# A change to a kernel

A Trainium2 kernel in Tile for eight cores. Each change is traced through the code before it is run; then its result is given, and at the end why.

## The inputs

From the reference program:

~~~python
D_MODEL = 1024
BATCH = 1
SEQ = 128
DEPTH = 1
DEC_BATCH = 1
DEC_SEQ = 2048
PAST_LEN = 128
GRID_W = 64
EPS = 1e-6
A_WIDTH = D_MODEL // 2
A_HEADS = 4
A_DV = A_WIDTH // A_HEADS
A_KWIDTH = A_WIDTH // 2
A_DK = A_KWIDTH // A_HEADS
A_RANK = 16
A_TAU = 16.0
A_CHUNK = 64
B_WIDTH = D_MODEL // 4
B_KSIZE = 31
C_WIDTH = D_MODEL // 4
C_HEADS = 4
C_HEAD_DIM = C_WIDTH // C_HEADS
C_CHUNK = 128
MIX_WIDTH = A_WIDTH + B_WIDTH + C_WIDTH
D_FF = 4 * D_MODEL
N_MOD = 6
IN_SPLITS = (
    A_KWIDTH,
    2 * A_KWIDTH,
    2 * A_KWIDTH + A_WIDTH,
    2 * A_KWIDTH + 2 * A_WIDTH,
    2 * A_KWIDTH + 2 * A_WIDTH + 2 * A_RANK,
    2 * A_KWIDTH + 2 * A_WIDTH + 2 * A_RANK + 2 * B_WIDTH,
)
IN_WIDTH = 2 * A_KWIDTH + 2 * A_WIDTH + 2 * A_RANK + 2 * B_WIDTH + 2 * C_WIDTH
kernel_name = "hybrid_gla_conformer_gmlp_diffusion_step"
_drawn_inputs = setup_float32
def setup_float32(seed: int = 0) -> dict:
    key = jax.random.key(0)
    ks = jax.random.split(key, 32)
    f32 = jnp.float32
    L = DEPTH
    def nrm(k, shape, scale):
        return jax.random.normal(k, shape, f32) * scale
    return {
        "x_prompt": nrm(ks[0], (BATCH, SEQ, D_MODEL), 1.0),
        "x_sample": nrm(ks[1], (DEC_BATCH, DEC_SEQ, D_MODEL), 1.0),
        "c": nrm(ks[2], (DEC_BATCH, D_MODEL), 1.0),
        "state_gla": nrm(ks[3], (DEC_BATCH, DEPTH, 2, A_HEADS, A_DK, A_DV), 1.0),
        "c_ctx": nrm(ks[4], (D_MODEL,), 1.0),
        "w_mod": nrm(ks[5], (L, D_MODEL, N_MOD * D_MODEL), 0.5 * D_MODEL ** -0.5),
        "b_mod": nrm(ks[6], (L, N_MOD * D_MODEL), 0.05),
        "norm1_g": 1.0 + nrm(ks[7], (L, D_MODEL), 0.05),
        "w_in": nrm(ks[8], (L, D_MODEL, IN_WIDTH), D_MODEL ** -0.5),
        "w_a_gate": nrm(ks[9], (L, 2, A_RANK, A_KWIDTH), A_RANK ** -0.5),
        "b_a_gate": nrm(ks[10], (L, 2, A_KWIDTH), 0.5),
        "a_norm_g": 1.0 + nrm(ks[11], (L, A_DV), 0.05),
        "w_dw": nrm(ks[12], (L, B_KSIZE, 1, B_WIDTH), B_KSIZE ** -0.5),
        "b_ln_g": 1.0 + nrm(ks[13], (L, B_WIDTH), 0.05),
        "b_ln_b": nrm(ks[14], (L, B_WIDTH), 0.05),
        "c_ln_g": 1.0 + nrm(ks[15], (L, C_WIDTH), 0.05),
        "c_ln_b": nrm(ks[16], (L, C_WIDTH), 0.05),
        "w_s": nrm(ks[17], (L, C_HEADS, C_CHUNK, C_CHUNK), C_CHUNK ** -0.5),
        "b_s": 1.0 + nrm(ks[18], (L, C_HEADS, C_CHUNK), 0.1),
        "w_out": nrm(ks[19], (L, MIX_WIDTH, D_MODEL), MIX_WIDTH ** -0.5),
        "norm2_g": 1.0 + nrm(ks[20], (L, D_MODEL), 0.05),
        "w_ff1": nrm(ks[21], (L, D_MODEL, D_FF), D_MODEL ** -0.5),
        "w_ff2": nrm(ks[22], (L, D_FF, D_MODEL), D_FF ** -0.5),
        "final_g": 1.0 + nrm(ks[23], (D_MODEL,), 0.05),
    }
def setup_float32(seed=0):
    import zlib
    import numpy as np
    out = dict(_drawn_inputs(seed))
    spreads = {}
    factors = {'state_gla': 8.0,
     'a_norm_g': 6.779,
     'b_ln_g': 8.0,
     'b_ln_b': 8.0,
     'c_ln_g': 8.0,
     'c_ln_b': 8.0,
     'b_s': 5.139,
     'norm2_g': 4.658}
    for name, (base, spread) in spreads.items():
        noise = np.random.default_rng([zlib.crc32(name.encode()), seed]).standard_normal(out[name].shape)
        drawn = base * np.exp(spread * noise) if base else spread * noise
        out[name] = __import__('jax').numpy.asarray(drawn.astype(out[name].dtype))
    for name, factor in factors.items():
        out[name] = (out[name] * factor).astype(out[name].dtype)
    return out
def setup_inputs():
    return {k: jnp.asarray(v).astype(jnp.bfloat16) for k, v in setup_float32(0).items()}
~~~

## The kernel

This version passes the check below. Parts that the changes do not touch are left out, as marked.

~~~python
import concourse.bass as bass
from concourse import mybir
from concourse.replica_groups import get_cc_xor_peer_info
BF = mybir.dt.bfloat16
F32 = mybir.dt.float32
AF = mybir.ActivationFunctionType
ALU = mybir.AluOpType
EPS = 1e-6
NARM = 512
ALL = [list(range(8))]
def input_shard_spec():
    eight = ("core_a", "core_b", "hbm")
# ... lines 13 to 18 left out
def kernel(tc, ins, outs):
    nc = tc.nc
    PE, ACT, DVE, POOL, SP = nc.tensor, nc.scalar, nc.vector, nc.gpsimd, nc.sync
    y_prompt, y_sample, new_state = outs
    W_IN, W_OUT, W_F1 = 0, 41984, 41984 + 16384
    NOSYNC = mybir.DependencyInfo(mybir.DependencyClass.NoSync, mybir.DependencyReason.SCHED_ONLY)
    SYNC = mybir.DependencyInfo(mybir.DependencyClass.Sync, mybir.DependencyReason.DATA)
    def after(later, earlier, why):
        tc.add_manual_dep(later.ins, earlier.ins.name, SYNC, reason=why)
    with (
        tc.tile_pool(name="wp", bufs=1) as wp,
        tc.tile_pool(name="keep", bufs=1) as kp,
        tc.psum_pool(name="ps", bufs=8) as pp,
    ):
        def ps(shape, dtype=F32, name="ps"):
            return pp.tile(shape, dtype, name=name, tag="ps")
# ... lines 35 to 38 left out
        def mt(shape, dtype, name, bufs=None, tag=None):
            tag = tag or name
            return mp.tile(shape, dtype, name=name, tag=tag) if bufs is None else mp.tile(
                shape, dtype, name=name, tag=tag, bufs=bufs)
# ... lines 43 to 47 left out
        mhalf = kt([128, 1], F32, "mhalf")
# ... lines 49 to 51 left out
        gate, trig = [], []
        def load(out, in_):
            d = SP.dma_start(out=out, in_=in_)
            if len(stream) >= DEPTH:
                after(d, stream[-DEPTH], "at most two weight loads in flight")
            elif gate and len(stream):
                after(d, gate[0], "weights behind the first exchange")
            stream.append(d)
        ENG = mybir.EngineType
        order = tc.manual_schedule(engines={ENG.PE, ENG.Activation, ENG.DVE, ENG.SP})
        order.__enter__()
        zt = mt([128, 128], BF, "zt")
        DVE.memset(zt[:], 0.0)
        wg = mt([33, 512], BF, "wg")
# ... lines 66 to 73 stand in the diff
        wmod = ins["w_mod"][0]
        xsrc = ins["x_sample"]
        vkeys = ("c", "c_ctx", "b_mod", "norm1_g", "norm2_g", "final_g", "b_ln_g", "b_ln_b", "a_norm_g", "c_ln_g",
                 "c_ln_b")
        voff, vn_, off = {}, {}, 0
        for key in vkeys:
            voff[key] = off
            n = 1
            for d in ins[key].shape:
# ... lines 83 to 86 left out
        def vload(eng, key):
            src = ins[key]
            full = src[:] if len(src.shape) == 1 else src[:].flatten()
            o = voff[key]
            dst = vst[0][o:o + vn_[key], :] if o < 58 else vst[1][o - 58:o - 58 + vn_[key], :]
            eng.dma_start(out=dst, in_=full.rearrange("(r p) -> r p", p=128))
        ACT.dma_start(out=xs[0][:], in_=xsrc[0, 0:128, :])
        vload(SP, "c")
        vload(SP, "c_ctx")
        nc.scalar.preload_act_table_set("gelu_apprx_tanh_and_others")
# ... lines 97 to 106 stand in the diff
                           pattern=[[-1, 128]], channel_multiplier=1)
        def vec(key, i=0, n=1):
            return vT[:, voff[key] + i:voff[key] + i + n]
        warm = ps([128, 128])
        def keep_warm(n):
            for _ in range(n):
                PE.matmul(warm[:], zt[:], zt[:], start=True, stop=True)
        keep_warm(26)
        vT = kt([128, 83], F32, "vT")
        cps = ps([128, 2], BF)
        PE.transpose(cps[:], vst[0][0:2, :], ident[0:2, 0:2])
        cth = mt([128, 2], F32, "cth")
        ACT.activation(out=cth[:], in_=cps[:], func=AF.Tanh, scale=0.5)
        chalf = mt([128, 2], F32, "chalf")
        DVE.tensor_single_scalar(out=chalf[:], in_=cps[:], scalar=0.5, op=ALU.mult)
        scT = mt([128, 2], BF, "scT")
        DVE.scalar_tensor_tensor(out=scT[:], in0=cth[:], scalar=1.0, in1=chalf[:], op0=ALU.add, op1=ALU.mult)
        keep_warm(5)
        def modmm(wm, nch, warm_at=None):
            mps = ps([128, nch, 2])
            for i in range(nch):
                if i == warm_at:
# ... lines 129 to 139 stand in the diff
                trig.append(cc.last_trigger)
                cc.wait_inc(recv, inc, acquire=[every[:]])
            return every
# ... lines 143 to 149 stand in the diff
            return t
        ss = mt([128, 3, 2], F32, "ss")
        rs = mt([128, 3], F32, "rs")
        dg = []
        def queue(p):
            if trig:
                tc.add_manual_dep(p.ins, trig[-1].ins.name, NOSYNC, reason="in this order")
# ... lines 157 to 185 stand in the diff
                PE.matmul(xhp[i][k // 4][:, k % 4, :], xs[i][:, k * 128:(k + 1) * 128], dg[i][:], start=(k % 4 == 0),
                          stop=True, skip_group_check=True)
        def staged(i, m, copy):
# ... lines 189 to 196 stand in the diff
        normed(1)
        staged(1, 0, ACT.copy)
# ... lines 199 to 206 stand in the diff
                                 in1=vec("norm1_g", 0, 8).unsqueeze(1).to_broadcast([128, 2, 8]))
        win = ins["w_in"][0].rearrange("(k p) n -> p k n", p=128)
        groups = {"lr": (1536, 1568), "k": (256, 512), "v": (512, 1024), "q": (0, 256), "glu": (1568, 2080),
                  "uv": (2080, 2592), "g": (1024, 1536)}
        wi = {}
        o = W_IN
        for g, (a, b) in groups.items():
            kk = 8 if b - a <= 256 else 4
            wi[g] = []
            for h in range(8 // kk):
                t = wp.tile([128, kk, b - a], BF, name=f"wi_{g}{h}", offset=o)
# ... lines 218 to 224 left out
        def W(g, k, a, b):
            kk = wi[g][0].shape[1]
            return wi[g][k // kk][:, k % kk, a:b]
        load_win("lr")
        load_win("k")
        SP.dma_start(out=wg[0:16, 0:256], in_=ins["w_a_gate"][0, 0])
        SP.dma_start(out=wg[16:32, 256:512], in_=ins["w_a_gate"][0, 1])
        SP.dma_start(out=wg[32:33, :], in_=ins["b_a_gate"][:].flatten().rearrange("(o n) -> o n", o=1))
        load_win("v")
        wds = ins["w_dw"][0].rearrange("t o (g c) -> t (o g) c", c=32)
        for t in range(4):
            n = 8 if t < 3 else 7
            SP.dma_start(out=wdr[0:n, :, t, :], in_=wds[t::4])
        wsr = mt([128, 4, 128], BF, "wsr")
        SP.dma_start(out=wsr[:], in_=ins["w_s"][0].rearrange("h p q -> p h q"))
        bsb = mt([128, 2, 128], BF, "bsb")
        for g in range(2):
            SP.dma_start(out=bsb[g * 64:(g + 1) * 64], in_=ins["b_s"][0].rearrange("(ct g) p -> g ct p", g=2)[g]
# ... lines 243 to 249 stand in the diff
        for h in range(2):
            load(wm2[:, 2048 * h:2048 * h + 2048], wmod[:, 2048 + 2048 * h:4096 + 2048 * h])
# ... lines 252 to 265 stand in the diff
            base = W_F1 + j * 16384 if j < 3 else W_IN
            for q in range(4):
                t = wp.tile([128, 8, 256], BF, name=f"f1_{j}{q}", offset=base + q * 4096)
# ... lines 269 to 275 stand in the diff
                           pattern=[[1, 128]], channel_multiplier=-1)
        POOL.affine_select(out=msk[:, 1, :], in_=msk[:, 1, :], compare_op=ALU.is_ge, fill=0.0, base=0,
                           pattern=[[-1, 128]], channel_multiplier=1)
        half = mt([128, 2], BF, "half")
        POOL.memset(half[:], 1.0 / 16)
        POOL.affine_select(out=half[:, 0:1], in_=half[:, 0:1], compare_op=ALU.is_ge, fill=0.0, base=63,
                           pattern=[[0, 1]], channel_multiplier=-1)
        POOL.affine_select(out=half[:, 1:2], in_=half[:, 1:2], compare_op=ALU.is_ge, fill=0.0, base=-64,
                           pattern=[[0, 1]], channel_multiplier=1)
        lrT = mt([33, 384], BF, "lrT")
        POOL.memset(lrT[32:33, :], 1.0)
# ... lines 287 to 296 left out
        xcpad = mt([128, 2, 476], BF, "xcpad")
        POOL.memset(xcpad[:], 0.0)
        sfx = mt([128, 9, 4], F32, "sfx")
        POOL.memset(sfx[:], 1.0)
        cmpt = mt([128, 2, 15], F32, "cmpt")
# ... lines 302 to 334 stand in the diff
            for k in range(8):
# ... lines 336 to 352 stand in the diff
            ACT.activation(out=lx[:], in_=lx[:], func=AF.Exp, scale=-1.0)
            ACT.activation(out=lx[:], in_=lx[:], func=AF.Ln, bias=1.0)
            t = mt([128, 512], BF, f"la{c}")
            DVE.scalar_tensor_tensor(out=t[:], in0=lps[c][:], scalar=0.0, in1=lx[:], op0=ALU.min, op1=ALU.subtract)
            la.append(t)
# ... lines 358 to 364 stand in the diff
            t = mt([128, 512], BF, f"vN{c}")
# ... lines 366 to 372 stand in the diff
        bps = []
        def cumul(c):
            bp = ps([128, 4, 128])
            for zh in range(4):
                PE.matmul(bp[:, zh, :], la[c][:, zh * 128:(zh + 1) * 128], tri[:, zh // 2, :], start=True, stop=True)
            tp = tot[c // 2][:, c % 2]
            for zh in range(4):
                PE.matmul(tp[:, zh, :], la[c][:, zh * 128:(zh + 1) * 128], half[:], start=True, stop=True)
            bps.append(bp)
        kd = []
        def decayed_k(c):
            e = mt([128, 4, 128], BF, f"en{c}", tag=f"en{c % 2}")
# ... lines 385 to 392 stand in the diff
        ACT.activation(out=et[:, 0:2], in_=tot[0][:], func=AF.Exp)
        es = mt([128, 3, 4], F32, "es")
        for z in range(2):
# ... lines 396 to 401 left out
        def ends(c):
            ke = mt([128, 4, 128], BF, "ke", bufs=2)
# ... lines 404 to 407 left out
        def turned(ke, copy):
            kp_ = ps([128, 4, 128], BF)
            for zh in range(4):
                PE.transpose(kp_[:, zh, :], ke[:, zh, :], ident[:])
            kn = mt([128, 4, 128], BF, "kn", bufs=2)
            copy(out=kn[:], in_=kp_[:])
            return kn
        def sums(c, kn):
            kv = ps([128, 4, 128])
            for zh in range(4):
                for g in range(2):
                    h = 2 * (zh % 2) + g
                    PE.matmul(kv[g * 64:g * 64 + 64, zh, :], kn[:, zh, g * 64:g * 64 + 64],
                              vN[c][:, h * 128:(h + 1) * 128], start=True, stop=True)
# ... lines 422 to 440 stand in the diff
        msg = mt([128, 4, 129], BF, "msg")
        DVE.tensor_tensor(out=msg[:, :, 128], in0=D[:, 0, :], in1=D[:, 1, :], op=ALU.mult)
        buf = mt([128, 1536], F32, "buf", tag="xh")
# ... lines 444 to 446 left out
        for z in range(2):
            near, far = z, 1 - z
            ACT.copy(out=A0s[:, 2 * z:2 * z + 2, :], in_=kvs[near][:, 2 * z:2 * z + 2, :])
            for zh in range(2 * z, 2 * z + 2):
                DVE.scalar_tensor_tensor(out=msg[:, zh, 0:128], in0=A0s[:, zh, :], scalar=et[:, far, zh, 1 - z:2 - z],
                                         in1=kvs[far][:, zh, :], op0=ALU.mult, op1=ALU.add)
        evs = mt([128, 8, 516], BF, "evs")
        with tc.collective(replica_groups=ALL, shared_outs=[evs[:]], sems=1) as cc:
            (recv,) = cc.sems
            inc = cc.remote_dma_broadcast_einops(evs[:], msg[:].rearrange("p a b -> p (a b)"), remote_sem=recv,
                                                 repeat="R p f -> S p R f")
            cc.wait_inc(recv, inc, acquire=[evs[:]])
        mod32 = mt([128, 32], BF, "mod32")
        DVE.tensor_tensor(out=mod32[:], in0=ident[:, 0:32], in1=ident[:, 32:64], op=ALU.add)
        for g in range(2, 4):
            DVE.tensor_tensor(out=mod32[:], in0=mod32[:], in1=ident[:, 32 * g:32 * g + 32], op=ALU.add)
        cwp = ps([128, 8, 8])
        for g in range(8):
            PE.matmul(cwp[:, g, :], wdr[:, g].rearrange("q t c -> q (t c)"), ident[0:8, 0:8], start=True, stop=True)
        cw = mt([128, 8, 8], BF, "cw")
        DVE.tensor_single_scalar(out=cw[:], in_=cwp[:], scalar=0.5, op=ALU.mult)
        dgw = wp.tile([128, 8, 8, 32], BF, name="dgw", offset=W_F1 + 2 * 16384)
# ... lines 469 to 477 stand in the diff
            DVE.tensor_copy(out=es[:, 2, zz], in_=et[:, 2, zz, 1 - z])
        decayed_k(2)
        ke2 = ends(2)
        qd = []
        for c in range(3):
            ep = mt([128, 4, 128], BF, "ep", bufs=2)
# ... lines 484 to 486 left out
            tq = mt([128, 4, n], BF, f"qd{c}")
            for z in range(2):
                e = ep[:, 2 * z:2 * z + 2, bass.ds(pid * 16, 16)] if c == 2 else ep[:, 2 * z:2 * z + 2, :]
                DVE.tensor_tensor(out=tq[:, 2 * z:2 * z + 2, :], in0=e, in1=qT[:, :, q0:q0 + n], op=ALU.mult)
            qd.append(tq)
        eD = mt([128, 4], F32, "eD")
# ... lines 493 to 533 stand in the diff
        cen_d = mt([128, 128], BF, "cen_d")
        DVE.tensor_tensor(out=cen_d[:], in0=ident[:], in1=cen_o[:], op=ALU.add)
        wsT = mt([128, 4, 128], BF, "wsT", tag="wg")
        tp = ps([128, 4, 128], BF)
        for h in range(4):
            PE.transpose(tp[:, h, :], wsr[:, h, :], ident[:])
        ACT.copy(out=wsT[:], in_=tp[:])
        xT = kt([128, 8, 272], BF, "xT")
        raws = [ps([128, 4, 256], BF) for _ in range(2)]
# ... lines 543 to 545 left out
        DVE.tensor_copy(out=xT[:, 0:4, 16:272], in_=raws[0][:])
        ACT.copy(out=xT[:, 4:8, 16:272], in_=raws[1][:])
        rsw = ps([128, 2, 128])
        for ct in range(2):
# ... lines 550 to 552 left out
        for ct in range(2):
# ... lines 554 to 556 left out
        DVE.tensor_copy(out=wso[:], in_=wsT[:, :, bass.ds(pid * 16, 16)])
        bso = mt([128, 2, 16], F32, "bso")
        DVE.tensor_copy(out=bso[:], in_=bsf[:, :, bass.ds(pid * 16, 16)])
        kv2 = sums(2, kn2)
        Ap = mt([128, 4, 128], BF, "Ap", tag="en1")
        ACT.copy(out=Ap[:], in_=kv2[:])
# ... lines 563 to 567 left out
        DVE.tensor_copy(out=msko[:], in_=msk[:, :, bass.ds(pid * 16, 16)])
        am = [[None, None] for _ in range(3)]
        for c in range(3):
            n = 16 if c == 2 else 128
            m = msko if c == 2 else msk
            aps = [ps([128, 4, n]) for g in range(2)]
            for zh in range(4):
                for g in range(2):
                    sl = slice(g * 64, g * 64 + 64)
                    PE.matmul(aps[g][:, zh, :], kd[c][sl, zh, :], qd[c][sl, zh, :], start=True, stop=True)
            for g in range(2):
                t = mt([128, 4, n], BF, f"am{c}{g}", tag=(("la0", "la1"), ("la2", "en0"), (None, None))[c][g])
                am[c][g] = t
                DVE.tensor_tensor(out=t[:].rearrange("p (z h) n -> p z h n", z=2),
                                  in0=aps[g][:].rearrange("p (z h) n -> p z h n", z=2),
                                  in1=m[:].unsqueeze(2).to_broadcast([128, 2, 2, n]), op=ALU.mult)
# ... lines 584 to 595 stand in the diff
        mcore = mt([128, 2, 8], F32, "mcore")
        DVE.tensor_copy(out=mcore[:], in_=cmpt[:, :, bass.ds(7 - pid, 8)])
        Wt = mt([128, 9, 4], F32, "Wt")
        Dm = mt([128, 8, 4], F32, "Dm")
        ed = evs[:].rearrange("p r (a b) -> p r a b", b=129)
        for z in range(2):
            zz = slice(2 * z, 2 * z + 2)
            mb = mcore[:, z, :].unsqueeze(2).to_broadcast([128, 8, 2])
            DVE.scalar_tensor_tensor(out=Dm[:, :, zz], in0=ed[:, :, zz, 128], scalar=-1.0, in1=mb, op0=ALU.add,
                                     op1=ALU.mult)
        DVE.tensor_single_scalar(out=Dm[:], in_=Dm[:], scalar=1.0, op=ALU.add)
# ... lines 607 to 611 left out
        DVE.tensor_tensor(out=Wt[:, 8, 0:2], in0=sfx[:, 0, 0:2], in1=Dm[:, 0, 0:2], op=ALU.mult)
        DVE.tensor_tensor(out=Wt[:, 8, 2:4], in0=sfx[:, 7, 2:4], in1=Dm[:, 7, 2:4], op=ALU.mult)
# ... lines 614 to 618 left out
        for j in range(9):
            if j < 4:
                dj = wp.tile([128, 4, 128], BF, name=f"dj{j}", offset=W_F1 + 2 * 16384 + 11648 + j * 1024)
            else:
                dj = mt([128, 4, 128], BF, f"dj{j}", bufs=2, tag=("ke", "ke", "kn", "kn", "ep")[j - 4])
            if j in (2, 5, 8):
                POOL.tensor_tensor(out=dj[:], in0=ident[:].unsqueeze(1).to_broadcast([128, 4, 128]),
                                   in1=Wt[:, j, :].unsqueeze(2).to_broadcast([128, 4, 128]), op=ALU.mult)
            elif j in (4, 6, 7):
                for zh in range(4):
                    ACT.mul(out=dj[:, zh, :], in_=ident[:], mul=Wt[:, j, zh:zh + 1])
            else:
# ... lines 631 to 659 stand in the diff
            yp = ps([128, 5, 64])
            for q in range(8):
                for g in range(4):
                    xr = xim[:, 4 * ct + g, 0:470].rearrange("p (r s) -> p r s", s=94)[:, :, 4 * q:4 * q + 64]
                    PE.matmul(yp[32 * g:32 * g + 32], dgw[:, 4 * ct + g, q, :], xr, start=(q == 0), stop=(q == 7))
            ypf = yp[:].rearrange("p a b -> p (a b)")
            ACT.copy(out=ybf[:, ct, 16:272], in_=ypf[:, 0:256])
# ... lines 667 to 672 stand in the diff
            POOL.tensor_tensor(out=ub[:, ct, 16:272].rearrange("p (c n) -> p c n", c=2),
                               in0=uT[:, ct, 16:272].rearrange("p (c n) -> p c n", c=2),
                               in1=bsf[:, ct, :].unsqueeze(1).to_broadcast([128, 2, 128]), op=ALU.mult)
        Sb = spare[:, 1536:2048].rearrange("p (z v) -> p z v", z=4)
        def entering(z):
            Sp = ps([128, 2, 128])
            for hp in range(2):
                for j in range(9):
                    zh = 2 * z + hp
                    src = ed[:, j, zh, 0:128] if j < 8 else s0[:, zh, :]
                    PE.matmul(Sp[:, hp, :], djs[j][:, zh, :], src, start=(j == 0), stop=(j == 8))
# ... lines 684 to 687 left out
        for ct in range(2):
# ... lines 689 to 695 left out
        def roots(n, sq, ones, name):
            v = ps([128, n, 3])
            for i in range(n):
                for o, (a, u) in enumerate(COL):
                    sqs_ = sq(i)
                    for t, x in enumerate(sqs_):
                        PE.matmul(v[:, i, o:o + 1], x[:, a:a + 128], ones[:, 0:1],
                                  start=(i == 0 and o == 0 and t == 0), stop=(t == len(sqs_) - 1),
                                  skip_group_check=True)
            r = mt([128, n, 3], F32, f"rc{name}")
            DVE.tensor_single_scalar(out=r[:], in_=v[:], scalar=EPS, op=ALU.add)
            rb = mt([128, n, 3], BF, f"rb{name}")
            POOL.tensor_tensor(out=rb[:].rearrange("p a b -> p (a b)"), in0=r[:].rearrange("p a b -> p (a b)"),
                               in1=mhalf[:].to_broadcast([128, 3 * n]), op=ALU.pow)
            return rb
        def spread(rb, i):
            p = ps([128, 272])
            for o, (a, u) in enumerate(COL):
# ... lines 714 to 719 stand in the diff
        for w in range(2):
            DVE.scalar_tensor_tensor(out=A2[:, w, :], in0=m2[:, w, 16:24], scalar=1.0, in1=vec("norm2_g", 0, 8),
                                     op0=ALU.add, op1=ALU.mult)
        for c in range(3):
# ... lines 724 to 726 left out
            sv = ps([128, 2, n])
            svb = mt([128, 2, n], BF, f"svb{n}", bufs=2)
# ... lines 729 to 748 left out
        def outputs_across(hp, ops):
            for c in range(2):
                for z in (1 - c, c):
                    zh = 2 * z + hp
# ... lines 753 to 773 left out
        def w_out(n, ks):
# ... lines 775 to 791 left out
        DVE.tensor_single_scalar(out=hgb[:], in_=vec("b_ln_g", 0, 4), scalar=0.5, op=ALU.mult)
        tz = mt([128, 2, 272], BF, "tz", tag="qT")
        zhs = []
        for ct in range(2):
# ... lines 796 to 800 left out
        for ct in range(2):
            ACT.activation(out=tz[:, ct, :], in_=zhs[ct][:], func=AF.Tanh, bias=hgb[:, 2 + ct:3 + ct])
        nc.scalar.preload_act_table_set("natural_log_exp_and_others")
        w_out(1, (6,))
        rb1 = headroots(1)
        w_out(1, (7,))
        for ct in range(2):
            DVE.tensor_scalar(out=zhs[ct][:], in0=zhs[ct][:], scalar1=hgb[:, 2 + ct:3 + ct], scalar2=None, op0=ALU.add)
        heads(0, rb0)
        for ct in range(2):
            DVE.scalar_tensor_tensor(out=mixT[:, 4 + ct, :], in0=tz[:, ct, :], scalar=1.0, in1=zhs[ct][:], op0=ALU.add,
                                     op1=ALU.mult)
# ... lines 813 to 819 stand in the diff
        load_f1(1)
        load_f1(2)
        load_f1(3)
        mixer.__exit__(None, None, None)
        with tc.tile_pool(name="late", bufs=1, reuse_waits="tile") as lp_:
            def lt(shape, dtype, name, bufs=None, tag=None):
                tag = tag or name
                return lp_.tile(shape, dtype, name=name, tag=tag) if bufs is None else lp_.tile(
                    shape, dtype, name=name, tag=tag, bufs=bufs)
# ... lines 829 to 841 left out
            def ff1(n, j):
# ... lines 843 to 845 left out
                c0 = (j % 2) * 128
# ... lines 847 to 851 left out
            def residual(n):
# ... lines 853 to 855 left out
                for i in range(8):
                    p = wops[n, i // m][:, i % m, :]
                    if n == 0 and i % m == 0:
                        i1 = min(i + m, 8)
# ... lines 860 to 877 left out
            def norm2(n, rs2):
                a0, b0 = GRP[n]
                for k in range(8):
                    xn = lt([128, b0 - a0], F32, "xn", bufs=4)
                    DVE.tensor_tensor(out=xn[:], in0=x1T[:, k, a0:b0], in1=rs2[:], op=ALU.mult)
                    for w, a, b in SEG[n]:
                        o, sc, sh = h2T[n][:, k, a - a0:b - a0], A2[:, w, k:k + 1], m2[:, w, 8 + k:9 + k]
# ... lines 885 to 919 left out
            last = tc.collective(replica_groups=ALL, shared_outs=[e[:, 1:8] for e in evY.values()], sems=8)
            cc = last.__enter__()
            slots = iter(cc.sems)
            stores = []
            def gather(sends):
                sent = [(next(slots),) + t for t in sends]
                done = next(slots)
                for arm in tc.SwitchCoreId([ENG.Pool], n=NARM):
# ... lines 928 to 930 left out
                    if rank:
                        to = route(rank)
                        for recv, e, y, (c0, c1) in sent:
                            cc.remote_dma(e[:, rank, c0:c1], y[:, c0:c1], remote_sem=recv, pid=to.peer_pid,
                                          routing_id=to.peer_routing_id, dma_engine_mask=to.peer_dma_mask,
                                          local_sem=done)
                        cc.wait_inc(done, len(sent) * bin(to.peer_dma_mask).count("1"),
                                    acquire_for_writing=[y for _, _, y, _ in sent], block_collective=True)
                    else:
                        cc.wait_entry_barrier(synchronizes=[e[:, 1:8] for _, e, _, _ in sent])
                        inc = sum(bin(route(r).peer_dma_mask).count("1") for r in range(1, 8))
                        for recv, e, y, (c0, c1) in sent:
                            cc.wait_inc(recv, inc, acquire=[e[:, 1:8, c0:c1]])
# ... lines 944 to 1006 left out
~~~

## The check

Each version is built for the chip and then run in the instruction-level simulator with its race detector on. The run must end, and the outputs must be finite and agree with the reference within bounds. A version can fail by a data race, a semaphore race, a deadlock, NaN or inf, wrong values, a read of memory that it has not written, or a refusal by the build. The simulator fills memory that was never written with NaN and refuses most reads of bytes that still belong to an earlier tile. Tile gives a tile its slot at its first write; tiles of one tag take their slots in the order in which the code first writes them, while other ready work may be reordered; a deadlock over slots is found when the kernel is built.

## Change 1, to the kernel above

~~~diff
--- before.py
+++ after.py
@@ -66,8 +66,7 @@
         DVE.memset(wg[:], 0.0)
         wdr = mt([8, 8, 4, 32], BF, "wdr")
         DVE.memset(wdr[:], 0.0)
-        xs = [mt([128, 1024], BF, f"x{i}") for i in range(3)]
-        xo = mt([16, 1024], BF, "xo")
+        xs = [mt([46 if i == 2 else 128, 1024], BF, f"x{i}") for i in range(3)]
         vst = [mt([58, 128], BF, "vst0"), mt([25, 128], BF, "vst1")]
         wm1 = mt([128, 2048], BF, "wm1")
         wm2 = wp.tile([128, 4096], BF, name="wm2", offset=W_F1 + 16384)
@@ -97,10 +96,11 @@
         for h in range(2):
             SP.dma_start(out=wm1[:, 1024 * h:1024 * h + 1024], in_=wmod[:, 1024 * h:1024 * h + 1024])
         SP.dma_start(out=xs[1][:], in_=xsrc[0, 128:256, :])
-        SP.dma_start(out=xs[2][:], in_=ins["x_prompt"][0])
+        pid = nc.partition_id()
+        for r, (start, n) in zip((0, 16, 31), ((pid * 16, 16), ((pid + 7) % 8 * 16 + 1, 15), ((pid + 1) % 8 * 16, 15))):
+            SP.dma_start(out=xs[2][r:r + n], in_=ins["x_prompt"][0, bass.ds(start, n), :])
         for key in vkeys[2:4]:
             vload(SP, key)
-        pid = nc.partition_id()
         ident = kt([128, 128], BF, "ident")
         POOL.memset(ident[:], 1.0)
         POOL.affine_select(out=ident[:], in_=ident[:], compare_op=ALU.is_equal, fill=0.0, base=0,
@@ -129,11 +129,8 @@
                     keep_warm(6)
                 PE.matmul(mps[:, i, :], wm[:, i * 128:(i + 1) * 128], scT[:], start=True, stop=True)
             return mps
-        def modx(mps, nch, name):
-            mine = mt([128, 2 * nch], BF, "mine" + name)
-            gate.append(DVE.tensor_copy(out=mine[:], in_=mps[:].rearrange("p i w -> p (i w)")))
-            every = mt([128, 8, 2 * nch], BF, "every1", tag="evs") if name == "1" else wp.tile(
-                [128, 8, 2 * nch], BF, name="every2", offset=W_F1 + 16384 + 8192)
+        def modx(mps, nch, mine, every):
+            gate.append(DVE.tensor_copy(out=mine[:, 0:2 * nch], in_=mps[:].rearrange("p i w -> p (i w)")))
             with tc.collective(replica_groups=ALL, shared_outs=[every[:]], sems=1) as cc:
                 (recv,) = cc.sems
                 inc = cc.remote_dma_broadcast_einops(every[:], mine[:], remote_sem=recv, repeat="R p f -> S p R f")
@@ -143,7 +140,8 @@
         def modT(every, nch, base, name):
             total = ps([128, nch, 2])
             for r in range(8):
-                PE.matmul(total[:].rearrange("p i w -> p (i w)"), ident[:], every[:, r, :], start=(r == 0), stop=(r == 7))
+                PE.matmul(total[:].rearrange("p i w -> p (i w)"), ident[:], every[:, r, 0:2 * nch], start=(r == 0),
+                          stop=(r == 7))
             t = kt([128, 2, nch], F32, "mod" + name)
             DVE.tensor_tensor(out=t[:], in0=total[:].rearrange("p i w -> p w i"), op=ALU.add,
                               in1=vec("b_mod", base, nch).unsqueeze(1).to_broadcast([128, 2, nch]))
@@ -157,29 +155,32 @@
             trig.append(p)
         def squares(i):
             for h, sl in enumerate((slice(0, 512), slice(512, 1024))):
-                junk = mt([128, 512], BF, "junk", bufs=2, tag="lx")
+                n = xs[i].shape[0]
+                junk = mt([n, 512], BF, "junk", bufs=2, tag="lx")
                 if h:
                     DVE.tensor_tensor_reduce(out=junk[:], in0=xs[i][:, sl], in1=xs[i][:, sl], scale=1.0 / 1024,
-                                             scalar=EPS, op0=ALU.mult, op1=ALU.add, accum_out=ss[:, i, 1:2])
+                                             scalar=EPS, op0=ALU.mult, op1=ALU.add, accum_out=ss[0:n, i, 1:2])
                 else:
                     ACT.activation(out=junk[:], in_=xs[i][:, sl], func=AF.Square, scale=1.0 / 32,
-                                   accum_out=ss[:, i, 0:1])
+                                   accum_out=ss[0:n, i, 0:1])
         def rms(i):
-            queue(POOL.tensor_tensor(out=ss[:, i, 0:1], in0=ss[:, i, 0:1], in1=ss[:, i, 1:2], op=ALU.add))
-            queue(POOL.tensor_tensor(out=rs[:, i:i + 1], in0=ss[:, i, 0:1], in1=mhalf[:], op=ALU.pow))
+            n = xs[i].shape[0]
+            queue(POOL.tensor_tensor(out=ss[0:n, i, 0:1], in0=ss[0:n, i, 0:1], in1=ss[0:n, i, 1:2], op=ALU.add))
+            queue(POOL.tensor_tensor(out=rs[0:n, i:i + 1], in0=ss[0:n, i, 0:1], in1=mhalf[0:n, :], op=ALU.pow))
         def diag(i, eng=DVE):
-            d = mt([128, 128], BF, f"dg{i}")
-            eng.tensor_scalar(out=d[:], in0=ident[:], scalar1=rs[:, i:i + 1], scalar2=None, op0=ALU.mult)
+            n = xs[i].shape[0]
+            d = mt([n, n], BF, f"dg{i}")
+            eng.tensor_scalar(out=d[:], in0=ident[0:n, 0:n], scalar1=rs[0:n, i:i + 1], scalar2=None, op0=ALU.mult)
             dg.append(d)
         squares(0)
         mps1 = modmm(wm1, 16, 8)
-        ev1 = modx(mps1, 16, "1")
+        ev1 = modx(mps1, 16, mt([128, 32], BF, "mine1"), mt([128, 8, 32], BF, "every1", tag="evs"))
         keep_warm(12)
         rms(0)
         squares(1)
         rms(1)
         diag(0)
-        xh = mt([128, 8, 384], BF, "xh")
+        xh = mt([128, 8, 256], BF, "xh")
         xhp = [[ps([128, 4, 128]) for _ in range(2)] for _ in range(2)]
         def normed(i):
             for k in range(8):
@@ -189,8 +190,6 @@
             copy(out=xh[:, 4 * m:4 * m + 4, i * 128:i * 128 + 128], in_=xhp[i][m][:])
         normed(0)
         keep_warm(4)
-        squares(2)
-        rms(2)
         diag(1)
         staged(0, 0, ACT.copy)
         staged(0, 1, DVE.tensor_copy)
@@ -199,8 +198,10 @@
         staged(1, 1, ACT.copy)
         vps0 = ps([128, 58], BF)
         PE.transpose(vps0[:], vst[0][:], ident[0:58, 0:58])
+        DVE.tensor_copy(out=vT[:, 0:58], in_=vps0[:])
+        squares(2)
+        rms(2)
         diag(2)
-        DVE.tensor_copy(out=vT[:, 0:58], in_=vps0[:])
         m1 = modT(ev1, 16, 0, "1")
         A1 = kt([128, 2, 8], F32, "A1")
         DVE.scalar_tensor_tensor(out=A1[:], in0=m1[:, :, 8:16], scalar=1.0, op0=ALU.add, op1=ALU.mult,
@@ -243,7 +244,6 @@
                          .partition_broadcast(64))
         for key in vkeys[4:]:
             vload(SP, key)
-        SP.dma_start(out=xo[:], in_=ins["x_prompt"][0, bass.ds(pid * 16, 16), :])
         load_win("q")
         load_win("glu")
         load_win("uv")
@@ -252,14 +252,7 @@
         load_win("g")
         s0 = mt([128, 4, 128], BF, "s0")
         sg = ins["state_gla"][0, 0].rearrange("z (hp g) d v -> z hp g d v", g=2)
-        for z in range(2):
-            for hp in range(2):
-                SP.dma_start(out=s0[:, z * 2 + hp, :], in_=sg[z, hp].rearrange("g d v -> (g d) v"))
         wo = []
-        for q in range(4):
-            t = wp.tile([128, 2, 1024], BF, name=f"wo{q}", offset=W_OUT + q * 4096)
-            load(t[:], ins["w_out"][0].rearrange("(k p) n -> p k n", p=128)[:, 2 * q:2 * q + 2, :])
-            wo.append(t)
         f1 = []
         f1s = ins["w_ff1"][0].rearrange("(k p) n -> p k n", p=128)
         def load_f1(j):
@@ -269,7 +262,15 @@
                 c0 = j * 1024 + q * 256
                 load(t[:], f1s[:, :, c0:c0 + 256])
                 f1.append(t)
-        load_f1(0)
+        def load_rest():
+            for z in range(2):
+                for hp in range(2):
+                    SP.dma_start(out=s0[:, z * 2 + hp, :], in_=sg[z, hp].rearrange("g d v -> (g d) v"))
+            for q in range(4):
+                t = wp.tile([128, 2, 1024], BF, name=f"wo{q}", offset=W_OUT + q * 4096)
+                load(t[:], ins["w_out"][0].rearrange("(k p) n -> p k n", p=128)[:, 2 * q:2 * q + 2, :])
+                wo.append(t)
+            load_f1(0)
         msk = mt([128, 2, 128], BF, "msk")
         POOL.memset(msk[:], 1.0)
         POOL.affine_select(out=msk[:, 0, :], in_=msk[:, 0, :], compare_op=ALU.is_ge, fill=0.0, base=0,
@@ -302,33 +303,41 @@
         POOL.memset(cmpt[:], 0.0)
         POOL.memset(cmpt[:, 0, 0:7], 1.0)
         POOL.memset(cmpt[:, 1, 8:15], 1.0)
-        xhp.append([ps([128, 4, 128]) for _ in range(2)])
-        normed(2)
-        keep_warm(8)
-        hTf = mt([128, 8, 445], BF, "hT")
-        POOL.memset(hTf[:, :, 430:445], 0.0)
-        hT = hTf[:, :, 30:430]
+        xhq = ps([128, 8, 46])
         for k in range(8):
-            if k == 1:
-                DVE.tensor_copy(out=xh[:, 6:8, 256:384], in_=xhp[2][1][:, 2:4, :])
-            (POOL if k == 7 else DVE).tensor_scalar(out=hT[:, k, 16:272], in0=xh[:, k, 0:256],
-                              scalar1=A1[:, 0, k:k + 1], scalar2=m1[:, 0, k:k + 1], op0=ALU.mult, op1=ALU.add)
-            if k >= 6:
-                POOL.tensor_scalar(out=hT[:, k, 272:400], in0=xh[:, k, 256:384], scalar1=A1[:, 1, k:k + 1],
-                                   scalar2=m1[:, 1, k:k + 1], op0=ALU.mult, op1=ALU.add)
+            PE.matmul(xhq[:, k, :], xs[2][:, k * 128:(k + 1) * 128], dg[2][:], start=(k == 0), stop=True,
+                      skip_group_check=True)
+        keep_warm(14)
+        hT = mt([128, 8, 302], BF, "hT")
+        for k in range(8):
+            if k in (2, 5):
+                ACT.activation(out=hT[:, k, 16:272], in_=xh[:, k, :], func=AF.Identity, scale=A1[:, 0, k:k + 1],
+                               bias=m1[:, 0, k:k + 1])
             else:
-                ACT.activation(out=hT[:, k, 272:400], in_=xhp[2][k // 4][:, k % 4, :], func=AF.Identity,
-                               scale=A1[:, 1, k:k + 1], bias=m1[:, 1, k:k + 1])
+                (POOL if k == 7 else DVE).tensor_scalar(out=hT[:, k, 16:272], in0=xh[:, k, :],
+                                                        scalar1=A1[:, 0, k:k + 1], scalar2=m1[:, 0, k:k + 1],
+                                                        op0=ALU.mult, op1=ALU.add)
+        xpt = mt([128, 8, 46], F32, "xpt")
+        DVE.tensor_tensor(out=xpt[:], in0=xhq[:], in1=A1[:, 1, :].unsqueeze(2).to_broadcast([128, 8, 46]), op=ALU.mult)
+        DVE.tensor_tensor(out=hT[:, :, 0:16], in0=xpt[:, :, 0:16],
+                          in1=m1[:, 1, 0:8].unsqueeze(2).to_broadcast([128, 8, 16]), op=ALU.add)
         half32 = mt([128, 2], F32, "half32")
         DVE.tensor_copy(out=half32[:], in_=half[:])
         tri = mt([128, 2, 128], BF, "tri")
         for z in range(2):
             DVE.tensor_scalar(out=tri[:, z, :], in0=msk[:, z, :], scalar1=1.0 / 16, scalar2=half32[:, z:z + 1],
                               op0=ALU.mult, op1=ALU.subtract)
-        def zT(grp, c0, n=128, a=16, b=400):
-            p = ps([n, b - a])
+        def zT(grp, c0, n=128, b=272):
+            p = ps([n, b])
             for k in range(8):
-                PE.matmul(p[:], W(grp, k, c0, c0 + n), hTf[:, k, a + 30:b + 30], start=(k == 0), stop=(k == 7))
+                PE.matmul(p[:], W(grp, k, c0, c0 + n), hT[:, k, 0:b], start=(k == 0), stop=(k == 7))
+            return p
+        def zown(grp, c0, n):
+            p = ps([128, n, 16])
+            for i in range(n):
+                for k in range(8):
+                    PE.matmul(p[:, i, :], W(grp, k, c0 + i * 128, c0 + i * 128 + 128), hT[:, k, 0:16], start=(k == 0),
+                              stop=(k == 7))
             return p
         def zN(grp, c, a, b):
             p = ps([128, b - a])
@@ -336,17 +345,25 @@
                 PE.matmul(p[:], hT[:, k, 16 + c * 128:16 + (c + 1) * 128], W(grp, k, a, b), start=(k == 0),
                           stop=(k == 7))
             return p
-        plr = zT("lr", 0, 32)
+        plr = ps([32, 272])
+        for a, b in ((16, 272), (0, 16)):
+            for k in range(8):
+                PE.matmul(plr[:, a:b], W("lr", k, 0, 32), hT[:, k, a:b], start=(k == 0), stop=(k == 7))
         pk0 = zT("k", 0)
-        ACT.copy(out=lrT[0:32, :], in_=plr[:])
+        ACT.copy(out=lrT[0:32, 0:256], in_=plr[:, 16:272])
+        msg0 = mt([128, 9, 16], BF, "msg0")
+        POOL.memset(msg0[:, 8, :], 0.0)
+        ACT.copy(out=msg0[0:32, 8, :], in_=plr[:, 0:16])
         nc.scalar.preload_act_table_set("natural_log_exp_and_others")
-        kT = mt([128, 2, 384], BF, "kT")
+        kT = mt([128, 2, 272], BF, "kT")
         DVE.tensor_copy(out=kT[:, 0, :], in_=pk0[:])
         lps, la = [], []
-        for c in range(3):
+        def logits(c):
             lp = ps([128, 512])
             PE.matmul(lp[:], lrT[:, c * 128:(c + 1) * 128], wg[:], start=True, stop=True)
             lps.append(lp)
+        logits(0)
+        logits(1)
         def log_gate(c):
             lx = mt([128, 512], F32, "lx", bufs=2)
             ACT.activation(out=lx[:], in_=lps[c][:], func=AF.Abs)
@@ -358,7 +375,17 @@
         log_gate(0)
         pk1 = zT("k", 128)
         DVE.tensor_copy(out=kT[:, 1, :], in_=pk1[:])
+        DVE.tensor_copy(out=msg0[:, 0:2, :], in_=kT[:, :, 0:16])
         log_gate(1)
+        pvo = zown("v", 0, 4)
+        DVE.tensor_copy(out=msg0[:, 2:6, :], in_=pvo[:])
+        ev0 = mt([128, 8, 9, 16], BF, "ev0")
+        with tc.collective(replica_groups=ALL, shared_outs=[ev0[:]], sems=1) as cc:
+            (recv,) = cc.sems
+            inc = cc.remote_dma_broadcast_einops(ev0[:].rearrange("p r f t -> p r (f t)"),
+                                                 msg0[:].rearrange("p f t -> p (f t)"), remote_sem=recv,
+                                                 repeat="R p f -> S p R f")
+            cc.wait_inc(recv, inc, acquire=[ev0[:]])
         vN = []
         def vload_(c):
             p = zN("v", c, 0, 512)
@@ -366,7 +393,6 @@
             DVE.tensor_copy(out=t[:], in_=p[:])
             vN.append(t)
         vload_(0)
-        log_gate(2)
         vload_(1)
         et = mt([128, 3, 4, 2], F32, "et")
         tot = [ps([128, 2, 4, 2]), None]
@@ -385,8 +411,11 @@
             ACT.activation(out=e[:], in_=bps[c][:], func=AF.Exp, scale=-1.0)
             tk = mt([128, 4, 128], BF, f"kd{c}")
             for z in range(2):
-                DVE.tensor_tensor(out=tk[:, 2 * z:2 * z + 2, :], in0=e[:, 2 * z:2 * z + 2, :],
-                                  in1=kT[:, :, c * 128:(c + 1) * 128], op=ALU.mult)
+                o, e_ = tk[:, 2 * z:2 * z + 2, :], e[:, 2 * z:2 * z + 2, :]
+                if c == 2:
+                    o, e_ = (t.rearrange("p z (r t) -> p z r t", r=8) for t in (o, e_))
+                DVE.tensor_tensor(out=o, in0=e_, op=ALU.mult, in1=kT[:, :, 16 + c * 128:144 + c * 128] if c < 2 else
+                                  ev0[:, :, 0:2, :].rearrange("p r f t -> p f r t"))
             kd.append(tk)
         cumul(0)
         cumul(1)
@@ -422,19 +451,20 @@
             return kv
         ke0 = ends(0)
         ke1 = ends(1)
-        vload_(2)
+        qT = mt([128, 2, 272], BF, "qT")
+        for hp in range(2):
+            p = zT("q", hp * 128)
+            ACT.mul(out=qT[:, hp, :], in_=p[:], mul=0.125)
         kn0 = turned(ke0, ACT.copy)
         kn1 = turned(ke1, DVE.tensor_copy)
-        tot[1] = ps([128, 1, 4, 2])
-        cumul(2)
-        qT = mt([128, 2, 272], BF, "qT")
-        DVE.tensor_copy(out=hTf[:, :, 30:46], in_=hTf[:, :, bass.ds(302 + pid * 16, 16)])
         hm = mt([128, 2], F32, "hm")
         DVE.tensor_copy(out=hm[:, 0:1], in_=cmpt[:, 1, bass.ds(7 + pid, 1)])
         DVE.tensor_copy(out=hm[:, 1:2], in_=cmpt[:, 0, bass.ds(pid, 1)])
+        POOL.tensor_tensor(out=xpt[:, :, 16:46], in0=xpt[:, :, 16:46],
+                           in1=m1[:, 1, 0:8].unsqueeze(2).to_broadcast([128, 8, 30]), op=ALU.add)
         for h in range(2):
-            DVE.tensor_scalar(out=hTf[:, :, 15 * h:15 * h + 15], in0=hTf[:, :, bass.ds(287 + 31 * h + pid * 16, 15)],
-                              scalar1=hm[:, h:h + 1], scalar2=None, op0=ALU.mult)
+            POOL.tensor_scalar(out=hT[:, :, 272 + 15 * h:287 + 15 * h], in0=xpt[:, :, 16 + 15 * h:31 + 15 * h],
+                               scalar1=hm[:, h:h + 1], scalar2=None, op0=ALU.mult)
         D = mt([128, 2, 4], F32, "D")
         for c in range(2):
             DVE.tensor_tensor(out=D[:, c, :], in0=et[:, c, :, 0], in1=et[:, c, :, 1], op=ALU.mult)
@@ -469,9 +499,19 @@
         for g in range(8):
             POOL.tensor_tensor(out=dgw[:, g], in0=mod32[:].unsqueeze(1).to_broadcast([128, 8, 32]),
                                in1=cw[:, g].unsqueeze(2).to_broadcast([128, 8, 32]), op=ALU.mult)
-        for hp in range(2):
-            p = zT("q", hp * 128, 128, 0, 272)
-            ACT.mul(out=qT[:, hp, :], in_=p[:], mul=0.125)
+        DVE.tensor_copy(out=lrT[0:32, 256:384].rearrange("p (r t) -> p r t", r=8), in_=ev0[0:32, :, 8, :])
+        logits(2)
+        vtp = ps([128, 4, 128], BF)
+        vTp = mt([128, 4, 128], BF, "vTp")
+        POOL.tensor_copy(out=vTp[:].rearrange("p h (r t) -> p r h t", r=8), in_=ev0[:, :, 2:6, :])
+        for h in range(4):
+            PE.transpose(vtp[:, h, :], vTp[:, h, :], ident[:])
+        log_gate(2)
+        vN.append(mt([128, 512], BF, "vN2"))
+        DVE.tensor_copy(out=vN[2][:], in_=vtp[:].rearrange("p h c -> p (h c)"))
+        pbs = [zT("glu", 256, 128, 302)]
+        tot[1] = ps([128, 1, 4, 2])
+        cumul(2)
         ACT.activation(out=et[:, 2:3], in_=tot[1][:], func=AF.Exp)
         for z in range(2):
             zz = slice(2 * z, 2 * z + 2)
@@ -493,41 +533,40 @@
         for z in range(2):
             zz = slice(2 * z, 2 * z + 2)
             DVE.tensor_tensor(out=eD[:, zz], in0=D[:, z, zz], in1=et[:, 1 - z, zz, z], op=ALU.mult)
-        qs, late_q = [], []
+        qs = []
         for c in range(2):
             t = spare[:, 512 * c + 512:512 * c + 1024].rearrange("p (z n) -> p z n", z=4)
             for zh in range(4):
                 z = zh // 2
                 sc = et[:, z, zh, z:z + 1] if c == z else eD[:, zh:zh + 1]
-                p = POOL.tensor_scalar(out=t[:, zh, :], in0=qd[c][:, zh, :], scalar1=sc, scalar2=None, op0=ALU.mult)
-                if c == 1:
-                    late_q.append(p)
+                POOL.tensor_scalar(out=t[:, zh, :], in0=qd[c][:, zh, :], scalar1=sc, scalar2=None, op0=ALU.mult)
             qs.append(t)
         nc.scalar.preload_act_table_set("gelu_apprx_tanh_and_others")
         ths = []
         for ct in range(2):
-            pb = zT("glu", 256 + ct * 128, 128, -30, 272)
+            if ct:
+                pbs.append(zT("glu", 384, 128, 302))
+            pb = pbs[ct]
             th = mt([128, 302], BF, "th", bufs=2)
             ACT.activation(out=th[:], in_=pb[:], func=AF.Tanh, scale=0.5)
             ths.append(th)
         kn2 = turned(ke2, ACT.copy)
         for ct in range(2):
             th = ths[ct]
-            pa = zT("glu", ct * 128, 128, -30, 272)
+            pa = zT("glu", ct * 128, 128, 302)
             rowsv = xcpad[:, ct, 0:470].rearrange("p (r s) -> p r s", s=94)[:, 0:4, 15:79]
             sides = xcpad[:, ct, 376:438].rearrange("p (h s) -> p h s", s=31)[:, :, 0:15]
-            for o, a, b in ((rowsv, 46, 302), (sides, 0, 30), (xcpad[:, ct, 391:407], 30, 46)):
+            for o, a, b in ((rowsv, 16, 272), (sides, 272, 302), (xcpad[:, ct, 391:407], 0, 16)):
                 i0, i1 = th[:, a:b], pa[:, a:b]
                 if b - a > 16:
-                    i0, i1 = (t.rearrange("p (r s) -> p r s", s=64 if a else 15) for t in (i0, i1))
+                    i0, i1 = (t.rearrange("p (r s) -> p r s", s=64 if a == 16 else 15) for t in (i0, i1))
                 DVE.scalar_tensor_tensor(out=o, in0=i0, scalar=1.0, in1=i1, op0=ALU.add, op1=ALU.mult)
         xim = wp.tile([128, 8, 472], BF, name="xim", offset=W_F1 + 2 * 16384 + 4096)
         xcd = nc.dram_tensor("xcd", (8, 32, 476), BF)
-        POOL.dma_start(out=xcd[:].rearrange("(a g) c l -> (g c) a l", a=2), in_=xcpad[:])
+        SP.dma_start(out=xcd[:].rearrange("(a g) c l -> (g c) a l", a=2), in_=xcpad[:])
         for t in range(4):
-            d = POOL.dma_start(out=xim[t * 32:(t + 1) * 32], in_=xcd[:, :, t:t + 472].rearrange("g c l -> c g l"))
-        for p in late_q:
-            tc.add_manual_dep(p.ins, d.ins.name, NOSYNC, reason="behind the convolution's rows")
+            SP.dma_start(out=xim[t * 32:(t + 1) * 32], in_=xcd[:, :, t:t + 472].rearrange("g c l -> c g l"))
+        load_rest()
         vps1 = ps([128, 25], BF)
         PE.transpose(vps1[:], vst[1][:], ident[0:25, 0:25])
         DVE.tensor_copy(out=vT[:, 58:83], in_=vps1[:])
@@ -584,12 +623,15 @@
         vga = buf[:, 0:768].rearrange("p (c w) -> p c w", c=3)
         vgs = [vga[:, c, :] for c in range(3)]
         mv = mt([128, 3, 2], F32, "mv")
-        for c in range(3):
+        mine2 = mt([128, 96], BF, "mine2")
+        pvg = zown("uv", 256, 2)
+        ACT.activation(out=mine2[:, 64:96].rearrange("p (c t) -> p c t", c=2), in_=pvg[:], func=AF.Gelu_apprx_tanh)
+        for c in range(2):
             p = zN("uv", c, 256, 512)
             ACT.activation(out=vgs[c], in_=p[:], func=AF.Gelu_apprx_tanh)
         uT = mt([128, 2, 272], BF, "uT")
         for ct in range(2):
-            p = zT("uv", ct * 128, 128, 0, 272)
+            p = zT("uv", ct * 128)
             ACT.activation(out=uT[:, ct, :], in_=p[:], func=AF.Gelu_apprx_tanh)
         ub = mt([128, 2, 272], BF, "ub")
         ug = mt([128, 2, 272], BF, "ug", tag="kT")
@@ -631,29 +673,36 @@
                 DVE.tensor_tensor(out=dj[:], in0=ident[:].unsqueeze(1).to_broadcast([128, 4, 128]),
                                   in1=Wt[:, j, :].unsqueeze(2).to_broadcast([128, 4, 128]), op=ALU.mult)
             djs.append(dj)
-        ev2 = modx(modmm(wm2, 32), 32, "2")
-        for c in range(3):
+        ev2 = modx(modmm(wm2, 32), 32, mine2,
+                   wp.tile([128, 8, 96], BF, name="every2", offset=W_F1 + 16384 + 8192))
+        rv = mt([128, 3], F32, "rv")
+        def moments(c):
             st = mt([128, 6], F32, "st", bufs=2)
             DVE.bn_stats(out=st[:], in_=vgs[c])
             DVE.bn_aggr(out=mv[:, c, :], in_=st[:])
-        rv = mt([128, 3], F32, "rv")
-        DVE.tensor_single_scalar(out=rv[:], in_=mv[:, :, 1], scalar=EPS, op=ALU.add)
-        POOL.tensor_tensor(out=rv[:], in0=rv[:], in1=mhalf[:].to_broadcast([128, 3]), op=ALU.pow)
+        def rv_of(a, b):
+            DVE.tensor_single_scalar(out=rv[:, a:b], in_=mv[:, a:b, 1], scalar=EPS, op=ALU.add)
+            POOL.tensor_tensor(out=rv[:, a:b], in0=rv[:, a:b], in1=mhalf[:].to_broadcast([128, b - a]), op=ALU.pow)
+        moments(0)
+        moments(1)
+        rv_of(0, 2)
         han = mt([128, 1], F32, "han")
         DVE.tensor_single_scalar(out=han[:], in_=vec("a_norm_g"), scalar=0.5, op=ALU.mult)
         G = mt([128, 4, 272], BF, "G")
         for h in range(4):
-            p = zT("g", h * 128, 128, 0, 272)
+            p = zT("g", h * 128)
             th = mt([128, 272], BF, "th", bufs=2)
             ACT.activation(out=th[:], in_=p[:], func=AF.Tanh, scale=0.5)
             DVE.scalar_tensor_tensor(out=G[:, h, :], in0=th[:], scalar=1.0, in1=p[:], op0=ALU.add, op1=ALU.mult)
             DVE.tensor_scalar(out=G[:, h, :], in0=G[:, h, :], scalar1=han[:], scalar2=None, op0=ALU.mult)
         vns = []
-        for c in range(3):
+        def vnorm(c):
             vn = mt([128, 256], BF, f"vn{c}")
             DVE.tensor_scalar(out=vn[:], in0=vgs[c], scalar1=mv[:, c, 0:1], scalar2=rv[:, c:c + 1],
                               op0=ALU.subtract, op1=ALU.mult)
             vns.append(vn)
+        vnorm(0)
+        vnorm(1)
         mixT = kt([128, 8, 272], BF, "mixT")
         ybf = mt([128, 2, 272], BF, "ybf")
         def conv(ct):
@@ -667,6 +716,15 @@
             ACT.copy(out=ybf[:, ct, 0:16], in_=ypf[:, 256:272])
         conv(0)
         conv(1)
+        vgp = ps([128, 2, 128], BF)
+        vgT = mt([128, 2, 128], BF, "vgT")
+        DVE.tensor_copy(out=vgT[:].rearrange("p c (r t) -> p r c t", r=8),
+                        in_=ev2[:, :, 64:96].rearrange("p r (c t) -> p r c t", c=2))
+        for ct in range(2):
+            PE.transpose(vgp[:, ct, :], vgT[:, ct, :], ident[:])
+        DVE.tensor_copy(out=vgs[2], in_=vgp[:].rearrange("p c n -> p (c n)"))
+        moments(2)
+        rv_of(2, 3)
         for ct in range(2):
             POOL.tensor_scalar(out=ug[:, ct, :], in0=uT[:, ct, :], scalar1=vec("c_ln_g", ct), scalar2=None, op0=ALU.mult)
             POOL.tensor_tensor(out=ub[:, ct, 0:16], in0=uT[:, ct, 0:16], in1=bso[:, ct, :], op=ALU.mult)
@@ -714,6 +772,7 @@
                 PE.matmul(p[:, a + u:a + 128], rb[:, i, o:o + 1].to_broadcast([128, 128]), ident[:, u:128], start=True,
                           stop=True)
             return p
+        vnorm(2)
         rbv = roots(1, lambda i: [sqc[:, ct, :] for ct in range(2)], ones_c, "v")
         m2 = modT(ev2, 32, 16, "2")
         A2 = kt([128, 2, 8], F32, "A2")
@@ -813,7 +872,7 @@
         w_out(0, (6, 7))
         tpo = ps([128, 8, 16], BF)
         for k in range(8):
-            PE.transpose(tpo[:, k, :], xo[:, k * 128:(k + 1) * 128], ident[0:16, 0:16])
+            PE.transpose(tpo[:, k, :], xs[2][0:16, k * 128:(k + 1) * 128], ident[0:16, 0:16])
         w_out(1, (0, 1))
         heads(1, rb1)
         DVE.tensor_copy(out=xT[:, :, 0:16], in_=tpo[:])
~~~

### Trace

1. Hunks in order.
- xs[2] shrinks to 46 rows and `xo` goes.
- Three SP loads fill xs[2] by `pid`.
- `modx` takes `mine` and `every` from its caller; `modT` slices `0:2 * nch`.
- `squares`, `rms` and `diag` use the row count; xh becomes 256 wide, and row group 2 moves later.
- The s0, wo and f1_0 loads move into `load_rest`.
- hT is [128,8,302], fed by xhq and xpt; `zT` is redefined and `zown` is new.
- Collective ev0 carries k, v and low-rank columns; chunk 2 is rebuilt from it.
- Halo masking moves to POOL; qT moves earlier; the convolution's DMAs go to SP.
- mine2 and ev2 grow to 96 columns; vgs[2] is rebuilt from ev2; tpo reads xs[2].

2. Rows of xs[2]. Starts are `pid * 16`, `(pid + 7) % 8 * 16 + 1` and `(pid + 1) % 8 * 16`, with counts 16, 15, 15 at partitions 0, 16, 31. For pid 0: rows 0..15, 113..127, 16..30. For pid 3: 48..63, 33..47, 64..78. For pid 7: 112..127, 97..111, 0..14. All stay within 128 and 16+15+15=46, so every partition is written. The wrapped rows need masking, which step 5 checks.

3. Is rs or ss read beyond row 46? `rms` writes `rs[0:n, i:i + 1]`, and `diag` reads `rs[0:n, i:i + 1]` with `ident[0:n, 0:n]`. The matmul contracts 46 rows of `xs[2]` with a 46×46 diagonal. xhq holds 8·46·4 = 1472 bytes, one bank. `start=(k == 0)` clears the bank's bits once; k=1..7 write disjoint columns whose bits are clear and so overwrite, as the Trainium skill's PSUM page says of groups on disjoint columns. All 368 columns are written.

4. hT columns. 16:272 come from xh for k=0..7 (ACT for 2 and 5, POOL for 7, DVE otherwise), and 0:16 from xpt. `zT` with b=272 reads exactly those. Columns 272:302 are read only by the glu calls with b=302. Their writer is `POOL.tensor_scalar(out=hT[:, :, 272 + 15 * h:287 + 15 * h]`, which stands before `pbs = [zT("glu", 256, 128, 302)]`. POOL touches only SBUF here; xhq is read by DVE, as a single PSUM input.

5. Masks. hm[:,0] is cmpt[:,1,7+pid], with ones at 8..14: zero for pid 0, one for 1..7. hm[:,1] is cmpt[:,0,pid], with ones at 0..6: zero for pid 7. Left rows go to 272:287 and right to 287:302. `sides` places h=0 at 376..390 and h=1 at 407..421, with own rows at 391..406. The rearrangement picks s=64 only for a=16, else 15. The order is contiguous, and both wraps are zeroed.

6. Several groups in one bank. plr is computed as 16:272, then 0:16; the second start clears bits, while finished data stays. `zown` closes each i before opening the next: i=0 covers eight k, then i=1, and the last is i=3 for v. No open partial sum loses its bits.

7. msg0: fields 0:2 from kT by DVE, 2:6 from pvo, field 8 by memset and then rows 0:32 by ACT. Fields 6 and 7? `DVE.tensor_copy(out=msg0[:, 2:6, :]` leaves 6 and 7 without a printed writer, yet `msg0[:].rearrange("p f t -> p (f t)")` sends all nine fields.

8. Recheck that layout. The tile is [128,9,16]; `zown("v", 0, 4)` fills only four. `ev0[:, :, 2:6, :]`, `0:2` and field 8 are the only consumers. Other writers of msg0: the memset `msg0[:, 8, :]` covers field 8 only. So columns 96:128 of msg0, in each partition, reach the broadcast unwritten. The send is a read by DMA of 288 bytes per partition, 64 of which were never written. The lines between (log_gate, vload_) are visible or belong to unchanged code that cannot name msg0, a new tile. No line closes this.

9. What follows from it? The simulator fills unwritten bytes with NaN, and the check lists a read of memory not written as a failure. The values are never consumed, so no output becomes NaN. The read itself is at the collective, the second exchange. Whether a DMA source is held to that test the Trainium skill does not say; the check's words name any read of memory that the version has not written.

10. Chunk 2. lrT[0:32, 256:384] takes ev0 field 8 in r, t order, which is the global prompt order r·16+t; row 32 was memset to 1. wg is still alive, since wsT with tag "wg" is first written later. vTp covers all h, r, t, and its transposes give token rows. decayed_k(2) views f, r, t against z, r, t: shapes 2, 8, 16 match. These consumed fields are all written.

11. PSUM slots near logits(2): bps0, bps1, lps2, vtp, pbs[0], tot[1] and bp2 make seven of eight, once msg has released kvs. log_gate(2) releases lps2 with no later PE work needed. No cycle shows.

12. SP order. The xcd store waits for xcpad, and `load_rest()` follows it. The weights that glu needs were issued before; s0, wo and f1_0 are first read in later code. xcd read-after-write needs a completion wait, since the DMA page states that queue order does not order DMAs; Tile supplies semaphores from recorded accesses.

13. ev2: mine2 0:64 is copied by DVE in `modx`, 64:96 by ACT from pvg (2·16), so all 96 are written. every2 takes 1536 bytes at W_F1+24576, within that 16384-byte block; the printed tiles there do not meet it. vgT fills 2·8·16 columns, and vgs[2], moments(2), rv_of(2,3) and vnorm(2) follow in order. `ev2[:, r, 0:64]` feeds modT.

14. tpo reads xs[2][0:16], the core's own raw rows, as xo did. Whether a left-out line reuses tag "x2" is not shown. Net SBUF growth is under 1 KiB; the total cannot be formed.

15. Weighing. Indices, masks, banks and slots close. The one place left open is msg0 fields 6 and 7, sent by the broadcast with no writer, certain on every schedule and met long before any output. The forecast is that the simulator stops there on an uninitialised read. The leftover doubt is whether the broadcast's source is checked, given that nothing consumes those fields.

Verdict before the run: it reads memory that it has not written, or goes out of bounds (chance of passing: 15 in 100).

### Result

The version read memory that it had not written, or went out of bounds.

~~~text
concourse.bass_interp.WorkerFailure: Worker process crashed during simulation: 6 (exit code 1)
Worker 6 raised RuntimeError: Attempt to read data for sbuf tensor msg0_441 (id: 68) accessed memory that's partially uninitialized
~~~

## Trying a fix

Steps 7 to 9 found this fault: `msg0_441` is `msg0`, whose fields 6 and 7 go unwritten into the ev0 broadcast, and worker 6 reports that read. A repair can write both fields before the send; widening the existing memset keeps the message's layout.

~~~diff
--- before.py
+++ after.py
@@ -353,5 +353,5 @@
         ACT.copy(out=lrT[0:32, 0:256], in_=plr[:, 16:272])
         msg0 = mt([128, 9, 16], BF, "msg0")
-        POOL.memset(msg0[:, 8, :], 0.0)
+        POOL.memset(msg0[:, 6:9, :], 0.0)
         ACT.copy(out=msg0[0:32, 8, :], in_=plr[:, 0:16])
         nc.scalar.preload_act_table_set("natural_log_exp_and_others")
~~~

Fields 0:2, 2:6 and 6:9 now cover all nine, so all 288 bytes per partition are written before the send. The memset still precedes the ACT copy into field 8, and space is unchanged. The other broadcast sources, 32 columns of mine1, 96 of mine2 and the whole of msg, are complete. The remaining risk is a fault that the early stop hid in the later exchange, the rebuilt chunk 2 or tile reuse; the traced indices close, so a pass is likelier. Chance of passing: 77 in 100.

The patched version passed the check.

The run confirms that writing fields 6 and 7 removes the stop, and that no later part of the change fails this check; the patched version was not run on a chip. It cures the fault, since every byte sent now has a writer, and undoes no part of the change. What it gives up is small: POOL fills two more fields, and at least 64 of the 288 bytes sent per partition still go unused (96 from partition 32 on, where field 8 is not read either).

## Why change 1 failed

The rule that decides the case comes from the check and the message: a broadcast like this one (`repeat=`) reads its whole source, and such a read of memory never written fails even where nothing consumes the bytes. Before the change there was no such tile among the printed broadcasts: they sent `mine1`, `mine2` and `msg`, each written in full.

On a chip (not run) fields 6 and 7 would carry whatever bits lay there; the code reads only `0:2`, `2:6` and field 8 of `ev0`, so no result would change. Only the checker objects.

The trace in hindsight. The forecast was right; steps 7 and 8 decided it, by listing the writers of `msg0` against the nine fields sent. The result settles the doubt of steps 9 and 15 for this broadcast: its source is tested though nothing consumes the fields.

Step 13 is false at "the printed tiles there do not meet it": `load_f1(1)` places its third tile, `f1_12`, at `base + q * 4096` = W_F1 + 16384 + 8192, the very offset of `every2`. The overlap did not decide the run: `load_f1(1)` stands after the printed reads of `ev2`, Tile makes the later tile's first write wait for the last use of the earlier one, and the patched version keeps both offsets.

Step 11 assumed that `kvs` had been released, and step 14 left the reuse of tag "x2" to unprinted lines; the patched version leaves both as they are and met neither a deadlock nor a stale read, in the build and the simulator only.

To carry over. When a change packs several pieces into one new tile and sends the whole tile to other cores, add up the fields written against the tile's declared shape; fields that no receiver uses still count as read by the send.
